# A change to a kernel

A Trainium2 kernel in Tile. Each change is traced through the code before it is run; then its result is given, and at the end why.

## The inputs

From the reference program:

~~~python
D_MODEL = 2048
BATCH = 1
SEQ = 512
DEPTH = 1
N_HEADS = 8
N_KV_HEADS = 2
HEAD_DIM = 128
ATTN_WIDTH = N_HEADS * HEAD_DIM
KV_WIDTH = N_KV_HEADS * HEAD_DIM
Q_BLOCK = 128
ROPE_THETA = 10000.0
ROPE_PAIRS = HEAD_DIM // 4
GRID_W = 64
LRU_WIDTH = D_MODEL // 2
LRU_BLOCKS = 8
LRU_BW = LRU_WIDTH // LRU_BLOCKS
LRU_C = 8.0
CONV_W = 4
CONV_PAD = (2, 1)
MIX_WIDTH = ATTN_WIDTH + LRU_WIDTH
IN_WIDTH = ATTN_WIDTH + 2 * KV_WIDTH + ATTN_WIDTH + 2 * LRU_WIDTH
SPLITS = (ATTN_WIDTH,
          ATTN_WIDTH + KV_WIDTH,
          ATTN_WIDTH + 2 * KV_WIDTH,
          2 * ATTN_WIDTH + 2 * KV_WIDTH,
          2 * ATTN_WIDTH + 2 * KV_WIDTH + LRU_WIDTH)
EPS = 1e-6
kernel_name = "hymba_griffin_axialrope_hybrid_block"
_drawn_inputs = setup_inputs
def setup_inputs(seed: int = 0) -> dict:
    key = jax.random.key(seed)
    ks = jax.random.split(key, 16)
    f32 = jnp.float32
    x = jax.random.normal(ks[0], (BATCH, SEQ, D_MODEL), f32)
    norm_w = 1.0 + 0.02 * jax.random.normal(ks[1], (D_MODEL,), f32)
    w_in = jax.random.normal(ks[2], (D_MODEL, IN_WIDTH), f32) * D_MODEL ** -0.5
    q_norm_w = 1.0 + 0.02 * jax.random.normal(ks[3], (HEAD_DIM,), f32)
    k_norm_w = 1.0 + 0.02 * jax.random.normal(ks[4], (HEAD_DIM,), f32)
    conv_w = jax.random.normal(ks[5], (CONV_W, 1, LRU_WIDTH), f32) * CONV_W ** -0.5
    conv_b = 0.01 * jax.random.normal(ks[6], (LRU_WIDTH,), f32)
    lru_wa = jax.random.normal(ks[7], (2, LRU_BLOCKS, LRU_BW, LRU_BW), f32) * LRU_BW ** -0.5
    lru_ba = 0.01 * jax.random.normal(ks[8], (2, LRU_WIDTH), f32)
    lru_wx = jax.random.normal(ks[9], (2, LRU_BLOCKS, LRU_BW, LRU_BW), f32) * LRU_BW ** -0.5
    lru_bx = 0.01 * jax.random.normal(ks[10], (2, LRU_WIDTH), f32)
    u = jax.random.uniform(ks[11], (2, LRU_WIDTH), f32, minval=0.9, maxval=0.999)
    a0 = u ** (1.0 / LRU_C)
    lru_lambda = jnp.log(a0) - jnp.log1p(-a0)
    attn_norm_w = 1.0 + 0.02 * jax.random.normal(ks[12], (ATTN_WIDTH,), f32)
    lru_norm_w = 1.0 + 0.02 * jax.random.normal(ks[13], (LRU_WIDTH,), f32)
    w_out = jax.random.normal(ks[14], (MIX_WIDTH, D_MODEL), f32) * MIX_WIDTH ** -0.5
    return {"x": x, "norm_w": norm_w, "w_in": w_in, "q_norm_w": q_norm_w, "k_norm_w": k_norm_w,
            "conv_w": conv_w, "conv_b": conv_b, "lru_wa": lru_wa, "lru_ba": lru_ba,
            "lru_wx": lru_wx, "lru_bx": lru_bx, "lru_lambda": lru_lambda,
            "attn_norm_w": attn_norm_w, "lru_norm_w": lru_norm_w, "w_out": w_out}
def setup_inputs(seed=0):
    import zlib
    import numpy as np
    out = dict(_drawn_inputs(seed))
    spreads = {}
    factors = {'norm_w': 3.044,
     'q_norm_w': 7.885,
     'k_norm_w': 7.817,
     'lru_ba': 54.462,
     'lru_bx': 42.226,
     'attn_norm_w': 31.492,
     'lru_norm_w': 29.702,
     'conv_b': 3.218}
    for name, (base, spread) in spreads.items():
        noise = np.random.default_rng([zlib.crc32(name.encode()), seed]).standard_normal(out[name].shape)
        drawn = base * np.exp(spread * noise) if base else spread * noise
        out[name] = __import__('jax').numpy.asarray(drawn.astype(out[name].dtype))
    for name, factor in factors.items():
        out[name] = (out[name] * factor).astype(out[name].dtype)
    return out
~~~

## The kernel

This version passes the check below. Parts that the changes do not touch are left out, as marked.

~~~python
import itertools
from contextlib import ExitStack
import numpy as np
import concourse.bass as bass
import concourse.tile as tile
from concourse import mybir
from concourse._compat import with_exitstack
from concourse.masks import make_identity
F32 = mybir.dt.float32
F32R = mybir.dt.float32r
AF = mybir.ActivationFunctionType
ALU = mybir.AluOpType
AX = mybir.AxisListType
P = 128
SEQ = 512
DM = 2048
KT = DM // P
NT = SEQ // P
HD = 128
NH = 8
NKV = 2
G = NH // NKV
NB = 8
EPS = 1e-6
GRID_W = 64
ROPE_PAIRS = HD // 4
ROPE_THETA = 10000.0
LRU_K2, LRU_B4 = 12, 9
ATT_K2, ATT_B4, ATT_PT = 9, 4, 2
AHEAD = 600
WARM, WARM2 = 10, 4
STEPS = 1, 3
SOON = 40
H = 256
C_Q, C_K, C_GA, C_XR, C_GL = 0, 1024, 1536, 2560, 3584
R_CW, R_CB, R_BA, R_BX, R_LAM, R_AN, R_LN, R_END = 0, 32, 40, 56, 72, 88, 96, 104
@with_exitstack
def hybrid_kernel(
    ctx: ExitStack,
    tc: tile.TileContext,
    x: bass.AP,
    norm_w: bass.AP,
    w_in: bass.AP,
    q_norm_w: bass.AP,
    k_norm_w: bass.AP,
# ... lines 46 to 53 left out
    lru_norm_w: bass.AP,
    w_out: bass.AP,
    rope: bass.AP,
    out: bass.AP,
):
    nc = tc.nc
    xf = x.rearrange("b s d -> (b s) d")
    of = out.rearrange("b s d -> (b s) d")
    pools, order = {}, {"left": [], "right": []}
    def opened(name, side):
        pools[name] = tc.alloc_tile_pool(name=name, bufs=1, side=side, reuse_waits="tile")
        order[side].append(name)
        return pools[name]
    def closed(*names):
        for name in names:
            for side in order.values():
                if side and side[-1] == name:
                    side.pop()
                    pools.pop(name).release()
    cp = opened("cp", "left")
    opened("wr", "left")
    opened("xw", "left")
    opened("end", "right").tile([P, 120], F32, tag="end", name="end")
    hring = opened("hq", "right").ring(8 * 2048, name="hring")
    aring = pools["hq"].ring(8 * 2048, name="aring")
    opened("lru", "right")
    ps = ctx.enter_context(tc.tile_pool(name="ps", bufs=4, space=bass.MemoryType.PSUM))
    dp = ctx.enter_context(tc.tile_pool(name="dp", bufs=1, space=bass.MemoryType.DRAM))
    cnt = [0]
    def nm(s):
        cnt[0] += 1
        return f"{s}_{cnt[0]}"
    def x2():
        return pools["xw"].tile([P, SEQ], F32R, tag="x2", bufs=32, name=nm("x2"))
    def work():
        return ("lru", LRU_K2, LRU_B4) if "lru" in pools else ("att", ATT_K2, ATT_B4)
    def k2(dt=F32, shape=(P, SEQ)):
        pool, n, _ = work()
        return pools[pool].tile(list(shape), dt, tag="k2", bufs=n, name=nm("k2"))
    def b4(dt=F32, shape=(P, 2, SEQ)):
        pool, _, n = work()
        return pools[pool].tile(list(shape), dt, tag="b4", bufs=n, name=nm("b4"))
    def ev():
        for pool, n in (("lru", 4), ("qkv", 8), ("fin", 4)):
            if pool in pools:
                return pools[pool].tile([P, SEQ], F32, tag="ev", bufs=n, name=nm("ev"))
    def pj():
        return ps.tile([P, SEQ], F32, tag="pj", name=nm("pj"))
    def mm():
        return ps.tile([P, SEQ], F32, tag="mm", name=nm("mm"))
    def const(shape, name, dt=F32):
        return cp.tile(list(shape), dt, tag=name, name=name)
    def f(ap):
        return ap.bitcast(F32)
    def mm3(acc, lh, ll, rh, rl, start, stop):
        nc.tensor.matmul(acc, lh, rh, start=start, stop=False)
        nc.tensor.matmul(acc, lh, rl, start=False, stop=False)
        nc.tensor.matmul(acc, ll, rh, start=False, stop=stop)
    ident = const([P, P], "ident")
    ones = const([P, P], "ones")
    nc.vector.memset(ones, 1.0)
    make_identity(nc, ident)
    nhalf = const([P, 48], "nhalf")
    nc.gpsimd.memset(nhalf, -0.5)
    nw_st = const([KT, P], "nw_st")
    vec_st = const([R_END, P], "vec_st")
    def vec_load():
        for lo, src in (
            (R_CW, conv_w.rearrange("t o (n p) -> (t o n) p", p=P)),
            (R_CB, conv_b.rearrange("(n p) -> n p", p=P)),
            (R_BA, lru_ba.rearrange("d (n p) -> (d n) p", p=P)),
            (R_BX, lru_bx.rearrange("d (n p) -> (d n) p", p=P)),
            (R_LAM, lru_lambda.rearrange("d (n p) -> (d n) p", p=P)),
            (R_AN, attn_norm_w.rearrange("(n p) -> n p", p=P)),
            (R_LN, lru_norm_w.rearrange("(n p) -> n p", p=P)),
        ):
            nc.sync.dma_start(vec_st[lo : lo + src.shape[0], :], src)
    nw = const([P, KT], "nw")
    vec = const([P, R_END], "vec")
    def columns(dst, src):
        n = src.shape[0]
        pt = mm()
        nc.tensor.transpose(pt[:, :n], src, ident[:n, :n])
        with tc.high_priority():
            nc.vector.tensor_copy(dst, pt[:, :n])
    def v1(r):
        return vec[:, r : r + 1]
    def wraw(w, r0, c0, queues=(nc.sync,)):
        raw = pools["wr"].tile([P, 2, SEQ], F32, tag="wr", bufs=3, name=nm("wr"))
        src = w[r0 : r0 + 2 * P, c0 : c0 + SEQ].rearrange("(k p) e -> p k e", p=P)
        nk = len(queues)
        for k, queue in enumerate(queues):
            ks = slice(k * 2 // nk, (k + 1) * 2 // nk)
            queue.dma_start(raw[:, ks, :], src[:, ks, :])
            yield raw
    def wraw_first(w, r0, c0, queue):
        raw = pools["wr"].tile([P, 2, SEQ], F32, tag="wr", bufs=3, name=nm("wr"))
        for k, lo, hi in ((0, 0, H), (0, H, SEQ), (1, 0, SEQ)):
            queue.dma_start(raw[:, k, lo:hi], w[r0 + k * P : r0 + (k + 1) * P, c0 + lo : c0 + hi])
            if hi == SEQ:
                yield raw
    turn_of = [0]
    def wsplit(raw, k, rounded=nc.scalar.copy, parts=1):
        turn_of[0] += k
        pool = pools["wx" if "wx" in pools and turn_of[0] % 2 else "xw"]
        hi = pool.tile([P, SEQ], F32R, tag="wh", bufs=4, name=nm("wh"))
        lo = pool.tile([P, SEQ], F32R, tag="wl", bufs=4, name=nm("wl"))
        cols = [slice(n * SEQ // parts, (n + 1) * SEQ // parts) for n in range(parts)]
        for c in cols:
            rounded(hi[:, c], raw[:, k, c])
        for c in cols:
            nc.vector.tensor_sub(lo[:, c], raw[:, k, c], f(hi[:, c]))
        return hi, lo
    def wload(w, r0, c0):
        with tc.high_priority(AHEAD):
            (raw,) = wraw(w, r0, c0)
            return [wsplit(raw, k) for k in range(2)]
    xh, xl = [None] * KT, [None] * KT
    ssq = const([P, NT, KT // 2], "ssq")
    def xload(c, queues=(nc.sync,)):
        xc = b4(shape=(P, NT, 2 * P))
        nk = len(queues)
        for k, queue in enumerate(queues):
            ks = slice(k * 2 * P // nk, (k + 1) * 2 * P // nk)
            cs = slice(c * 2 * P + ks.start, c * 2 * P + ks.stop)
            queue.dma_start(xc[:, :, ks], xf[:, cs].rearrange("(t p) d -> p t d", p=P))
            yield xc
    def xturn(xc, kk, parts=1):
        xh[kk], xl[kk] = x2(), x2()
        n = NT // parts
        for h in range(parts):
# ... lines 185 to 192 left out
            )
    def turned_x(xc, kk, parts=1):
        for rest in list(xturn(xc, kk, parts)):
            rest()
    def xsquare(xc, c):
        for t in range(NT):
            nc.vector.scalar_tensor_tensor(
                xc[:, t, :], xc[:, t, :], 1.0, xc[:, t, :], op0=ALU.mult, op1=ALU.mult,
                accum_out=ssq[:, t, c : c + 1],
            )
    def xchunk(c):
        with tc.high_priority(AHEAD):
            (xc,) = xload(c)
        yield
        with tc.high_priority(AHEAD):
            for k in range(2):
                turned_x(xc, 2 * c + k)
        xsquare(xc, c)
        yield
    def rsqrt_mean(dst, src, n, width):
        nc.gpsimd.tensor_scalar(dst, src, 1.0 / n, EPS, op0=ALU.mult, op1=ALU.add)
        nc.gpsimd.tensor_tensor(dst, dst, nhalf[:, :width], op=ALU.pow)
    rstd = const([P, NT], "rstd")
    rbc = const([P, SEQ], "rbc")
    line_sb = const([NT, P], "line_sb")
    def rows(dst, col):
        pt = mm()
        nc.tensor.transpose(pt[:NT, :P], col, ident)
        nc.vector.tensor_copy(line_sb, pt[:NT, :P])
        line = dp.tile([1, SEQ], F32, tag=nm("line"), bufs=1, name=nm("line"))
        nc.gpsimd.dma_start(line.rearrange("o (t p) -> (o t) p", p=P), line_sb)
        nc.gpsimd.dma_start(dst, line.broadcast_to([P, SEQ]))
    def xstats():
        s = const([P, NT], "xsum")
        nc.vector.reduce_sum(s, ssq, axis=AX.X)
        rsqrt_mean(rstd, s, DM, NT)
        yield
        rows(rbc, rstd)
    def proj_feat(c0, acc, first=None, given={}):
        acc += [pj() for _ in range(4)]
        for c in range(KT // 2):
            if c == 0 and first:
                for k, (wh, wl) in enumerate(first):
                    for j, (w, x_) in enumerate(((wh, xh), (wl, xh), (wh, xl))):
                        for e in range(4):
                            nc.tensor.matmul(
                                acc[e], w[:, e * P : (e + 1) * P], x_[k],
                                start=k == 0 and j == 0, stop=False,
                            )
                            if (j, e) in ((1, 1), (2, 3)):
                                yield c, 2 * k + j - 1
                        if (k, j) == (0, 0):
                            yield None
                continue
            ws = given[c] if c in given else wload(w_in, c * 2 * P, c0)
            for e in range(4):
                es = slice(e * P, (e + 1) * P)
                for k, (wh, wl) in enumerate(ws):
                    kk = 2 * c + k
                    mm3(acc[e], wh[:, es], wl[:, es], xh[kk], xl[kk], kk == 0, kk == KT - 1)
                yield c, e
    def tok_block(acc, w, r0, c0, lh, ll, nk):
        acc += [pj() for _ in range(NT)]
        for c in range(nk // 2):
            ws = wload(w, r0 + c * 2 * P, c0)
            for t in range(NT):
                ts_ = slice(t * P, (t + 1) * P)
                for k, (wh, wl) in enumerate(ws):
                    kk = 2 * c + k
                    mm3(acc[t], lh[kk][:, ts_], ll[kk][:, ts_], wh, wl, kk == 0, kk == nk - 1)
                yield c, t
    def proj_tok(c0, acc):
        yield from tok_block(acc, w_in, 0, c0, xh, xl, KT)
    def weave(fill, chain):
        for n in chain:
            for _ in range(n):
                next(fill, None)
    def drain(fill):
        for _ in fill:
            pass
    c1 = const([P, 2 * NB], "c1")
    c2 = const([P, 2 * NB], "c2")
    def lru_consts():
        lam = vec[:, R_LAM : R_LAM + 2 * NB]
        w = 2 * NB
        a, y, s, s2, acc = (const([P, w], f"lc{j}") for j in range(5))
        nc.vector.tensor_scalar(a, lam, -1.0, None, op0=ALU.mult)
        nc.vector.tensor_tensor(a, a, lam, op=ALU.max)
        nc.scalar.activation(y, a, AF.Exp, scale=-1.0)
        nc.vector.tensor_scalar(s, y, 2.0, None, op0=ALU.add)
        nc.vector.reciprocal(s, s)
        nc.vector.tensor_mul(s, s, y)
        nc.vector.tensor_mul(s2, s, s)
        nc.vector.tensor_scalar(acc, s2, 1.0 / 17, 1.0 / 15, op0=ALU.mult, op1=ALU.add)
        for j in (13, 11, 9, 7, 5, 3, 1):
            nc.vector.tensor_mul(acc, acc, s2)
            nc.vector.tensor_scalar(acc, acc, 1.0 / j, None, op0=ALU.add)
        nc.vector.tensor_mul(acc, acc, s)
        nc.vector.tensor_scalar(a, lam, -1.0, 0.0, op0=ALU.mult, op1=ALU.max)
        nc.vector.scalar_tensor_tensor(a, acc, 2.0, a, op0=ALU.mult, op1=ALU.add)
        nc.vector.tensor_scalar(c1, a, -8.0, None, op0=ALU.mult)
        nc.vector.tensor_scalar(c2, a, -4.0, None, op0=ALU.mult)
    hp, ap_ = [None] * (NB // 2), [None] * (NH // 2)
    sums = {}
    def evac_bc(acc):
        res = []
        with tc.high_priority():
            for a in acc:
                e = ev()
                nc.vector.tensor_mul(e, a, rbc)
                res.append(e)
        return res
    gate_maps = {}
    def gate_loads(half):
        for n in range(4 * half, 4 * half + 4):
            gr = k2(shape=(P, 4, P))
            with tc.high_priority(AHEAD):
                nc.sync.dma_start(gr[:, 0:2, :], lru_wa[:, n].rearrange("d c e -> c d e"))
                nc.sync.dma_start(gr[:, 2:4, :], lru_wx[:, n].rearrange("d c e -> c d e"))
            yield gr
    def lru_half(half, acc):
        grs = gate_maps.pop(half, None) or list(gate_loads(half))
        xrs = evac_bc(acc)
        for b in range(0, 4, 2):
            bs = slice(b, b + 2)
            steps = ((6, 4, 8, 4), (10, 5, 8, 5))[half][bs]
            yield from lru_pair(4 * half + b, xrs[bs], grs[bs], steps, 99 if half and b else 0)
    def lru_pair(n0, xrs, grs, steps, rest):
# ... lines 321 to 370 left out
        for b, n in enumerate((n0, n0 + 1)):
# ... lines 372 to 379 left out
            if b == 0:
                hp[n // 2] = hring.tile([P, 2, SEQ], F32, name=nm("hs"))
            nc.vector.tensor_add(hp[n // 2][:, b, :], i[:, 0, :], i[:, 1, :])
    def lru_squares():
        hsum = pools["rot"].tile([P, 2, SEQ], F32, tag="hsum", name="hsum")
        nc.scalar.activation(hsum, hp[0], AF.Square)
        for pair in hp[1:]:
            yield 2
            sq = pools["rot"].tile([P, 2, SEQ], F32, tag="hsq", bufs=1, name=nm("hsq"))
            nc.scalar.activation(sq, pair, AF.Square)
            nc.vector.tensor_add(hsum, hsum, sq)
        nc.vector.tensor_add(hsum[:, 0, :], hsum[:, 0, :], hsum[:, 1, :])
        sums["l"] = [hsum[:, 0, :]]
    def rope_consts():
        rq, rk = (pools["rope"].tile([P, NT, 2, HD], F32, name=n, tag=n) for n in ("rq", "rk"))
        for dst, src, sc in ((rk, k_norm_w, 1.0), (rq, q_norm_w, HD**-0.5)):
# ... lines 396 to 407 left out
    def evac_tok(acc, tile_of):
        res = []
        with tc.high_priority():
            for t in range(NT):
                e = tile_of()
                nc.scalar.activation(e, acc[t], AF.Identity, scale=rstd[:, t : t + 1])
                res.append(e)
        return res
    def norm_rope(es, nh, tab):
        es = [e[:, : nh * HD].rearrange("p (h d) -> p h d", d=HD) for e in es]
        rs = []
        for e in es:
            r = pools["rot"].tile([P, nh], F32, tag=f"rr{nh}", bufs=NT, name=nm("rr"))
            for h in range(nh):
                sq = pools["rot"].tile([P, HD], F32, tag="sh", bufs=1, name=nm("sh"))
                nc.scalar.activation(sq, e[:, h, :], AF.Square, accum_out=r[:, h : h + 1])
            rsqrt_mean(r, r, HD, nh)
            rs.append(r)
        for t, (e, r) in enumerate(zip(es, rs)):
            sq = pools["rot"].tile([P, nh, HD], F32, tag="sq", bufs=2, name=nm("sq"))
            nc.vector.tensor_mul(e, e, r[:, :, None].broadcast_to([P, nh, HD]))
            for s in range(2):
                nc.vector.tensor_mul(
                    sq.rearrange("p h (a s d) -> p h a s d", s=2, d=32)[:, :, :, s, :],
                    e.rearrange("p h (a s d) -> p h a s d", s=2, d=32)[:, :, :, 1 - s, :],
                    tab[:, t, 1, :].rearrange("p (a s d) -> p a s d", s=2, d=32)[:, None, :, s, :]
                    .broadcast_to([P, nh, 2, 32]),
                )
            nc.vector.tensor_mul(e, e, tab[:, t, 0, :][:, None, :].broadcast_to([P, nh, HD]))
            nc.vector.tensor_add(e, e, sq)
        return es
    kth, ktl = [None] * NKV, [None] * NKV
    vh = [None] * NT
    vl = [None] * NT
    def turn(rot, h):
        pt = mm()
        for t in range(NT):
            nc.tensor.transpose(pt[:, t * P : (t + 1) * P], rot[t][:, h, :], ident)
        return pt
    def split_ps(pt, hi, lo):
        nc.scalar.copy(hi, pt)
        nc.vector.tensor_sub(lo, pt, f(hi))
    def kv(es):
        rot = norm_rope(es, NKV, rk)
        yield 20
        opened("wx", "right")
        for t in range(NT):
            vv = es[t][:, NKV * HD :]
            vt = pools["qkv"].tile([P, 2, NKV * HD], F32R, tag="v", bufs=NT, name=nm("v"))
            vh[t], vl[t] = vt[:, 0, :], vt[:, 1, :]
            nc.scalar.copy(vh[t], vv)
            nc.vector.tensor_sub(vl[t], vv, f(vh[t]))
        yield from lru_squares()
        for h in range(NKV):
            yield (16, 4)[h]
            kt = pools["qkv"].tile([P, 2, SEQ], F32R, tag="kt", bufs=NKV, name=nm("kt"))
            kth[h], ktl[h] = kt[:, 0, :], kt[:, 1, :]
            split_ps(turn(rot, h), kth[h], ktl[h])
        r = group_rstd(sums["l"], "r_l", NB * P)
        yield 4
        rows(gbc, r)
    def turned(rot, h):
        q = b4(F32R)
        soon(split_ps, turn(rot, h), q[:, 0, :], q[:, 1, :])
        return q[:, 0, :], q[:, 1, :]
    def weights(q, g, t):
        qh, ql = q
        tt = slice(t * P, (t + 1) * P)
        sc = mm()
        mm3(sc, qh[:, tt], ql[:, tt], kth[g], ktl[g], True, True)
        return soon(softmax, sc)
    def soon(what, *given):
        with tc.high_priority(SOON):
            return what(*given)
    def softmax(sc):
        mx = pools["att"].tile([P, 1], F32, tag="mx", bufs=16, name=nm("mx"))
        nc.vector.tensor_reduce(mx, sc, axis=AX.X, op=ALU.max, negate=True)
        p = k2()
        sm = pools["att"].tile([P, 1], F32, tag="sm", bufs=16, name=nm("sm"))
        nc.scalar.activation(p, sc, AF.Exp, bias=mx, accum_out=sm)
        nc.vector.reciprocal(sm, sm)
        nc.gpsimd.tensor_scalar(p, p, sm, 0.0, op0=ALU.mult, op1=ALU.add)
        return p
    def turn_weights(p, t, pth, ptl):
        tt = slice(t * P, (t + 1) * P)
        pt = mm()
        for s in range(NT):
            nc.tensor.transpose(pt[:, s * P : (s + 1) * P], p[:, s * P : (s + 1) * P], ident)
        p3 = pt.rearrange("p (s q) -> p s q", q=P)
        soon(split_ps, p3, pth[:, :, tt], ptl[:, :, tt])
    def values(h, pth, ptl):
        gs = slice(h // G * HD, (h // G + 1) * HD)
        o = mm()
        for s in range(NT):
            mm3(o, vh[s][:, gs], vl[s][:, gs], pth[:, s, :], ptl[:, s, :], s == 0, s == NT - 1)
        if h % 2 == 0:
            ap_[h // 2] = aring.tile([P, 2, SEQ], F32, name=nm("av"))
        av, asum = ap_[h // 2][:, h % 2, :], sums["a"]
        nc.vector.tensor_copy(av, o)
        if h == 0:
            nc.scalar.activation(asum, av, AF.Square)
        else:
            sq = k2()
            nc.scalar.activation(sq, av, AF.Square)
            nc.gpsimd.tensor_add(asum, asum, sq)
    def attention(rots):
        qs, ps_, pts = {h: turned(rots[0], h) for h in range(2)}, {}, {}
        yield 13
        for d in range(2 * NH + 3):
            h, half = divmod(d - 4, 2)
            if h >= 0 and half == 0:
                values(h, *pts.pop(h))
            h, half = divmod(d - 2, 2)
            if 0 <= h < NH:
                if half == 0:
                    pts[h] = [
                        pools["att"].tile([P, NT, SEQ], F32R, tag="pt", bufs=ATT_PT, name=nm("pt"))
                        for _ in range(2)
                    ]
                for t in (2 * half, 2 * half + 1):
                    turn_weights(ps_.pop((h, t)), t, *pts[h])
            h, half = divmod(d, 2)
            if h < NH:
                if half == 1 and h + 2 < NH:
                    qs[h + 2] = turned(rots[(h + 2) // G], (h + 2) % G)
                for e, t in enumerate((2 * half, 2 * half + 1)):
                    ps_[h, t] = weights(qs[h], h // G, t)
                    yield STEPS[e]
            elif d < 2 * NH + 2:
                yield sum(STEPS)
            else:
                yield 0
    def gate(gs, pairs, row, sig):
        for e, g in enumerate(gs):
            if e == 0 or sig is not k2:
                ss = [sig() for _ in gs] if sig is k2 else [sig()]
                for s, src in zip(ss, gs if sig is k2 else [g]):
                    nc.scalar.activation(s, src, AF.Silu)
            s = ss[e] if sig is k2 else ss[0]
            yield 4
            dst = pairs[e // 2][:, e % 2, :]
            nc.vector.scalar_tensor_tensor(
                dst, dst, v1(row + e), s, op0=ALU.mult, op1=ALU.mult
            )
    def fin_s(shape=(P, SEQ)):
        return pools["fin"].tile(list(shape), F32, tag="s", bufs=2, name=nm("s"))
    def group_rstd(src, name, n):
        pr = mm()
        for t in range(NT):
            for k, part in enumerate(src):
                nc.tensor.matmul(
                    pr[:, t : t + 1], part[:, t * P : (t + 1) * P], ones[:, 0:1],
                    start=k == 0, stop=k == len(src) - 1,
                )
        r = const([P, NT], name)
        nc.vector.tensor_copy(r, pr[:, :NT])
        rsqrt_mean(r, r, n, NT)
        return r
    gbc = const([P, SEQ], "gbc")
    def normed(pair):
        nc.vector.tensor_mul(pair, pair, gbc[:, None, :].broadcast_to([P, 2, SEQ]))
    P1, Q6, Q5, Q7, P2, Q3, Q4 = (0, 0), (5, 5), (4, 3), (3, 4), (2, 2), (6, 1), (1, 6)
    def halves(t):
        return t.rearrange("p k (j e) -> p (k j) e", e=H)
    def combine(src, op):
        res = pools["fin"].tile([P, 4, H], F32, tag="t4", bufs=2, name=nm("t4"))
# ... lines 574 to 583 left out
    def seven(src, op, hi, lo):
        src = halves(src)
        res = combine(src, op)
        yield
        for to, part in ((slice(0, 3), src[:, 1:4]), (slice(3, 7), res)):
            nc.scalar.copy(hi[:, to], part)
            nc.vector.tensor_sub(lo[:, to], part, f(hi[:, to]))
            yield
    def kept(pool, n=7):
        return [pool.tile([P, n, H], F32R, tag=t, bufs=1, name=t) for t in (nm("mh"), nm("ml"))]
    mixed = [[(NH + 2 * q) * P, None] for q in range(4)] + [[2 * q * P, None] for q in range(4)]
    NW, WF = 7, 3
    wn = [0]
    def operand(src):
        i = wn[0] % NW
        wn[0] += 1
        pool = pools["fin" if i < WF else "out"]
        hi, lo = (
            pool.tile([P, SEQ], F32R, tag=f"{t}{i}", bufs=1, name=nm(t)) for t in ("oh", "ol")
        )
        nc.scalar.copy(hi, src)
        nc.vector.tensor_sub(lo, src, f(hi))
        return hi, lo
    def load(src):
        tag, n = ("rw", 10) if "out" in pools else ("wr", 3)
        pool = pools["out" if "out" in pools else "wr"]
        raw = pool.tile([P, SEQ], F32, tag=tag, bufs=n, name=nm(tag))
        nc.sync.dma_start(raw, src)
        return raw
    def blk(i, k, j):
        r0 = mixed[i][0] + k * P
        return w_out[r0 : r0 + P, j * SEQ : (j + 1) * SEQ]
    TA, TB, TC, TD = range(4)
    tsum = [
        [dp.tile([P, 2, SEQ], F32, tag=f"ts{c}{k}", bufs=1, name=nm("ts")) for k in range(4)]
        for c in range(4)
    ]
    def sums_in_dram():
        def two(c, k, j):
            r0 = mixed[2 * c][0]
            w = w_out[r0 : r0 + 4 * P, j * SEQ : (j + 1) * SEQ]
            return w.rearrange("(n k p) e -> p k n e", k=2, p=P)[:, k]
        def put(c, t, src):
            nc.gpsimd.dma_start(tsum[c][t], src)
        def add(c, t, src):
            nc.gpsimd.dma_start(tsum[c][t], src, accum_op=ALU.add)
        for c0 in (0, 2):
            cs = (c0, c0 + 1)
            for c in cs:
                yield put(c, TA, two(c, 0, 1))
                yield put(c, TB, two(c, 1, 0))
            for c in cs:
                yield add(c, TA, two(c, 0, 0))
                yield add(c, TB, two(c, 0, 0))
            for c in cs:
                yield put(c, TC, tsum[c][TA])
            for c in cs:
                yield add(c, TC, two(c, 1, 0))
            for c in cs:
                yield put(c, TD, tsum[c][TC])
            for c in cs:
                yield add(c, TD, two(c, 1, 1))
    def out_loads(g, second, i):
        add = nc.vector.tensor_add
        if g == 0:
            t = [tsum[i // 2][k][:, i % 2, :] for k in range(4)]
            for src in (
                (blk(i, 1, 1), blk(i, 1, 0), t[TD]) if second else (blk(i, 0, 1), t[TC], t[TA], t[TB])
            ):
                yield load(src)
        elif not second:
            b12, b11, b21 = load(blk(i, 0, 3)), load(blk(i, 0, 2)), load(blk(i, 1, 2))
            yield b12
            add(b12, b12, b11)
            kept_c[i] = aring.tile([P, SEQ], F32, name=nm("tc"))
            add(kept_c[i], b12, b21)
            add(b11, b11, b21)
            yield kept_c[i]
            yield b12
            yield b11
        else:
            b22, b21 = load(blk(i, 1, 3)), load(blk(i, 1, 2))
            yield b22
            add(kept_c[i], kept_c[i], b22)
            yield b21
            yield kept_c[i]
    kept_c = {}
    PASS = (((0, "P1"), (5, "Q6"), (4, "Q5"), (3, "Q7")), ((2, "P2"), (6, "Q3"), (1, "Q4")))
    TAIL, PIECES, LAST_USE = 2, 13, 22
    def uses():
        for g in range(2):
            for second in range(2):
                ops = len(PASS[second])
                for i in range(8 - TAIL):
                    for k in range(ops):
                        yield g, second, k, i
                for k in range(ops):
                    for i in range(8 - TAIL, 8):
                        yield g, second, k, i
    order_ = list(uses())
    ready, src_of, todo_ = {}, {}, [0]
    def prepare(upto):
        while todo_[0] < min(upto, len(order_)):
            g, second, k, i = use = order_[todo_[0]]
            todo_[0] += 1
            if (g, second, i) not in src_of:
                src_of[g, second, i] = out_loads(g, second, i)
            ready[use] = operand(next(src_of[g, second, i]))
    def residual(g):
        for t in range(NT):
            nc.sync.dma_start(xts[g][t], xf[t * P : (t + 1) * P, 2 * g * SEQ : 2 * (g + 1) * SEQ])
    def residual_tiles():
        return [
            pools["out"].tile([P, 2 * SEQ], F32, tag="xt", bufs=NT, name=nm("xt")) for _ in range(NT)
        ]
    def store(g, t, j, part=slice(0, SEQ), queue=None):
        cs = slice(j * SEQ + part.start, j * SEQ + part.stop)
        os_ = slice(2 * g * SEQ + cs.start, 2 * g * SEQ + cs.stop)
        (queue or nc.gpsimd).dma_start(of[t * P : (t + 1) * P, os_], xts[g][t][:, cs])
    xts = {}
    def outputs(work):
        bank, tmp, at, held, kept_back = {}, {}, [0], [], []
        def take(key):
            bank[key] = pj() if at[0] % 8 >= 4 else mm()
            at[0] += 1
            return bank[key]
        def tm(tag, s):
            tmp[tag, s] = fin_ev()
            return tmp[tag, s]
        def fin_ev():
            return pools["fin"].tile([P, SEQ], F32, tag="ev", bufs=4, name=nm("ev"))
        def done(g, name, s, half=None):
            xt = xts[g]
            b00, b01 = xt[s][:, :SEQ], xt[s][:, SEQ:]
# ... lines 718 to 742 left out
            else:
                hs = slice(half * H, (half + 1) * H)
                v.tensor_add(b01[:, hs], bank[name, s, half][:, :H], b01[:, hs])
                store(g, s, 1, hs, (nc.sync, nc.scalar)[half])
        def mult(use, s, half=None):
            g, second, k, i = use
            a, name = PASS[second][k]
# ... lines 750 to 787 left out
    ctx.enter_context(tc.manual_schedule(engines={mybir.EngineType.PE}))
    a1, a2, a3, a4, a5 = [], [], [], [], []
    warm, wv = mm(), ones.bitcast(mybir.dt.bfloat16)
    def busy(n):
        for _ in range(n):
            nc.tensor.matmul(warm[:, : 2 * P], wv[:, :P], wv, start=True, stop=True)
# ... lines 794 to 796 left out
    s1.enter_context(tc.manual_schedule(engines={mybir.EngineType.SP}))
    s2 = ExitStack()
    s2.enter_context(
        tc.manual_schedule(engines={mybir.EngineType.Activation, mybir.EngineType.DVE})
# ... lines 801 to 804 left out
        xs, ws = xload(0, queues), wraw_first(w_in, 0, C_XR, nc.sync)
        nc.scalar.dma_start(nw_st, norm_w.rearrange("(k p) -> k p", p=P))
        xc, raw = next(xs), next(ws)
# ... lines 808 to 819 left out
    for step in proj_feat(C_XR, a1, first, given):
        if step is None:
            with tc.high_priority():
                first.append(wsplit(raw, 1))
                turned_x(xc, 1)
            xsquare(xc, 0)
            next(next(loads), None)
            given[1] = wload(w_in, 2 * P, C_XR)
            continue
        c, e = step
        if (e == 0 or e == 2) and c:
            next(next(loads, iter(())), None)
        if (e, c) == (2, 0) or (e == 1 and c) or (e, c) in ((3, 1), (3, 2)):
            next(next(turns, iter(())), None)
        if (c, e) == (1, 2):
            given[2] = wload(w_in, 4 * P, C_XR)
            s2.close()
        if (c, e) == (2, 3):
            vec_load()
        if (c, e) == (5, 3):
            columns(vec, vec_st)
        if c == KT // 2 - 2 and e in (0, 1):
            with tc.high_priority():
                next(stats, None)
            gate_maps.setdefault(0, []).extend(itertools.islice(maps, 2))
    s1.close()
    lru_consts()
    jobs = sums_in_dram()
    fill = proj_feat(C_XR + SEQ, a2)
    weave(fill, lru_half(0, a1))
    drain(fill)
    rq, rk = rope_consts()
    kvs = []
    def kv_proj():
        yield from proj_tok(C_K, a3)
        kvs.extend(
            evac_tok(
                a3, lambda: pools["rope"].tile([P, SEQ], F32, tag="kv", bufs=NT, name=nm("kv"))
            )
        )
    weave(kv_proj(), lru_half(1, a2))
    closed("lru")
    opened("rot", "left")
    opened("qkv", "right")
    rots = []
    def q_proj(c0, acc):
        yield from proj_tok(c0, acc)
        rots.append(norm_rope(evac_tok(acc, ev), G, rq))
    def both():
        yield from q_proj(C_Q, a4)
        yield from q_proj(C_Q + SEQ, a5)
    fill = both()
    weave(fill, kv(kvs))
    drain(fill)
    closed("rot", "rope", "wx")
    sums["a"] = pools["qkv"].tile([P, SEQ], F32, tag="asum", name="asum")
    opened("att", "right")
    late = []
    def gates():
        todo = iter(())
        for n, (c0, row) in enumerate(((C_GL, R_LN), (C_GL + SEQ, R_LN + 4), (C_GA, R_AN))):
            acc, wait = [], 8 * (n > 0)
            for k, _ in enumerate(proj_feat(c0, acc)):
                if 32 * n + k >= 16 and k % 2 == 0:
                    next(jobs, None)
                if n == 0 and k >= 16 and k % 4 == 0:
                    normed(hp[k // 4 - 4])
                if wait == 0:
                    wait = next(todo, 99)
                wait -= 1
                yield
            if n < 2:
                todo = gate(evac_bc(acc), hp[2 * n : 2 * n + 2], row, k2)
            else:
                late.extend(evac_bc(acc))
    fill = gates()
    with tc.manual_schedule(engines={mybir.EngineType.Pool}):
        weave(fill, attention(rots))
        for _ in range(6):
            next(fill)
    r = group_rstd([sums["a"]], "r_a", NH * HD)
    closed("att", "qkv")
    opened("fin", "right")
    for _ in range(3):
        next(fill)
    rows(gbc, r)
    def build(i, pair, where):
        mixed[i][1] = hi, lo = where(7)
        return seven(pair, ALU.subtract, hi, lo)
    for q in range(4):
        for _ in range(2):
            next(fill, None)
        drain(build(q, hp[q], lambda n: kept(pools["fin"])))
    drain(fill)
    def later():
        for pair in ap_[:2]:
            normed(pair)
        yield 6
        todo = gate(late, ap_[:2], R_AN, fin_s)
        for _ in range(3):
            yield next(todo)
        drain(
            build(4, ap_[0], lambda n: [hring.tile([P, n, H], F32R, name=nm(t)) for t in ("mh", "ml")])
        )
        yield from todo
        for pair in ap_[2:]:
            normed(pair)
    acc = []
    fill = proj_feat(C_GA + SEQ, acc)
    weave(fill, later())
    drain(fill)
    gs = evac_bc(acc)
    with tc.high_priority(AHEAD):
        prepare(2)
    closed("xw", "wr")
    opened("out", "left")
    last_mixed = [kept(pools["out"]) for _ in range(3)]
    with tc.high_priority(AHEAD):
        prepare(NW - 1)
    xts[0] = residual_tiles()
    def last_gates():
        yield from build(5, ap_[1], lambda n: last_mixed[0])
        for i in (6, 7):
            for e in range(2):
                k = 2 * (i - 6) + e
                sg, dst = fin_s(), ap_[i - 4][:, e, :]
                nc.scalar.activation(sg, gs[k], AF.Silu)
                nc.vector.scalar_tensor_tensor(
                    dst, dst, v1(R_AN + 4 + k), sg, op0=ALU.mult, op1=ALU.mult
                )
                yield
            yield from build(i, ap_[i - 4], lambda n: last_mixed[i - 5])
    with tc.manual_schedule(
        engines={mybir.EngineType.Activation, mybir.EngineType.DVE, mybir.EngineType.SP}
# ... lines 954 to 957 left out
def _rope_table():
    s = np.arange(SEQ)
    row = (s // GRID_W).astype(np.float32)
    col = (s % GRID_W).astype(np.float32)
    ex = -np.arange(ROPE_PAIRS, dtype=np.float32) / np.float32(ROPE_PAIRS)
    inv = np.power(np.float32(ROPE_THETA), ex).astype(np.float32)
    ar, ac = row[:, None] * inv[None, :], col[:, None] * inv[None, :]
    cos = [np.cos(ar), np.cos(ar), np.cos(ac), np.cos(ac)]
    sin = [-np.sin(ar), np.sin(ar), -np.sin(ac), np.sin(ac)]
    return np.stack([np.concatenate(cos, 1), np.concatenate(sin, 1)], 1).astype(np.float32)
_INS = [
# ... lines 969 to 971 left out
def kernel(**inputs):
# ... lines 973 to 977 left out
    for name, a in given + [("rope", _rope_table())]:
        arrays[f"in_{name}_dram"] = a
        args.append(
            nc.dram_tensor(
# ... lines 982 to 984 left out
    args.append(nc.dram_tensor("out_0_dram", (1, SEQ, DM), F32, kind="ExternalOutput").ap())
# ... lines 986 to 990 left out
~~~

## The check

Each version is built for the chip and then run in the instruction-level simulator with its race detector on. The run must end, and the outputs must be finite and agree with the reference within bounds. A version can fail by a data race, a semaphore race, a deadlock, NaN or inf, wrong values, a read of memory that it has not written, or a refusal by the build. The simulator fills memory that was never written with NaN and refuses most reads of bytes that still belong to an earlier tile. Tile gives a tile its slot at its first write; tiles of one tag take their slots in the order in which the code first writes them, while other ready work may be reordered; a deadlock over slots is found when the kernel is built. The race detector takes semaphore waits and drains, with what follows from them, as order. Queue order serves between TensorE's matmuls and transposes, except in the row-tile case below; on another engine it does not order a compute instruction's write after an earlier compute instruction's read, whatever the distance. It also counts as data races, when nothing orders them, two engines on one PSUM bank and 32-partition quadrant, reads included; two matmuls from different row tiles of one tiling mode into one bank and quadrant; and two Pool instructions in which different Q7 cores both read or both write the same 16 partitions, the cores being counted from each operand's start partition. A wait on an engine's compute instruction covers its earlier compute instructions. Most reads of SBUF or PSUM bytes last written under another tensor's name are refused, padding included.

## Change 1, to the kernel above

~~~diff
--- before.py
+++ after.py
@@ -26,11 +26,12 @@
 ROPE_PAIRS = HD // 4
 ROPE_THETA = 10000.0
 LRU_K2, LRU_B4 = 12, 9
-ATT_K2, ATT_B4, ATT_PT = 9, 4, 2
+ATT_K2, ATT_B4, ATT_PT = 7, 3, 2
 AHEAD = 600
 WARM, WARM2 = 10, 4
 STEPS = 1, 3
 SOON = 40
+XS_FIRST = 2
 H = 256
 C_Q, C_K, C_GA, C_XR, C_GL = 0, 1024, 1536, 2560, 3584
 R_CW, R_CB, R_BA, R_BX, R_LAM, R_AN, R_LN, R_END = 0, 32, 40, 56, 72, 88, 96, 104
@@ -94,7 +95,7 @@
         pool, _, n = work()
         return pools[pool].tile(list(shape), dt, tag="b4", bufs=n, name=nm("b4"))
     def ev():
-        for pool, n in (("lru", 4), ("qkv", 8), ("fin", 4)):
+        for pool, n in (("lru", 4), ("qkv", 10), ("fin", 4)):
             if pool in pools:
                 return pools[pool].tile([P, SEQ], F32, tag="ev", bufs=n, name=nm("ev"))
     def pj():
@@ -115,7 +116,8 @@
     make_identity(nc, ident)
     nhalf = const([P, 48], "nhalf")
     nc.gpsimd.memset(nhalf, -0.5)
-    nw_st = const([KT, P], "nw_st")
+    nw_st = k2(shape=(KT, P))
+    marks = [const([P, 16], f"mark{n}") for n in range(8)]
     vec_st = const([R_END, P], "vec_st")
     def vec_load():
         for lo, src in (
@@ -228,6 +230,16 @@
         rsqrt_mean(rstd, s, DM, NT)
         yield
         rows(rbc, rstd)
+    jobs, job_of = {}, [0]
+    def paced(ws):
+        if "all" in jobs:
+            wl = ws[1][1]
+            for _ in range(2 if job_of[0] % 5 == 3 else 1):
+                m = marks[job_of[0] % len(marks)]
+                job_of[0] += 1
+                nc.vector.tensor_copy(m[:, 0:1], f(wl[:, 0:1]))
+                nc.gpsimd.tensor_copy(m[:, 8:9], m[:, 0:1])
+                next(jobs["all"], None)
     def proj_feat(c0, acc, first=None, given={}):
         acc += [pj() for _ in range(4)]
         for c in range(KT // 2):
@@ -245,6 +257,7 @@
                             yield None
                 continue
             ws = given[c] if c in given else wload(w_in, c * 2 * P, c0)
+            paced(ws)
             for e in range(4):
                 es = slice(e * P, (e + 1) * P)
                 for k, (wh, wl) in enumerate(ws):
@@ -255,6 +268,7 @@
         acc += [pj() for _ in range(NT)]
         for c in range(nk // 2):
             ws = wload(w, r0 + c * 2 * P, c0)
+            paced(ws)
             for t in range(NT):
                 ts_ = slice(t * P, (t + 1) * P)
                 for k, (wh, wl) in enumerate(ws):
@@ -447,6 +461,7 @@
     def split_ps(pt, hi, lo):
         nc.scalar.copy(hi, pt)
         nc.vector.tensor_sub(lo, pt, f(hi))
+    r_lru = []
     def kv(es):
         rot = norm_rope(es, NKV, rk)
         yield 20
@@ -463,9 +478,7 @@
             kt = pools["qkv"].tile([P, 2, SEQ], F32R, tag="kt", bufs=NKV, name=nm("kt"))
             kth[h], ktl[h] = kt[:, 0, :], kt[:, 1, :]
             split_ps(turn(rot, h), kth[h], ktl[h])
-        r = group_rstd(sums["l"], "r_l", NB * P)
-        yield 4
-        rows(gbc, r)
+        r_lru.append(group_rstd(sums["l"], "r_l", NB * P))
     def turned(rot, h):
         q = b4(F32R)
         soon(split_ps, turn(rot, h), q[:, 0, :], q[:, 1, :])
@@ -503,7 +516,7 @@
         if h % 2 == 0:
             ap_[h // 2] = aring.tile([P, 2, SEQ], F32, name=nm("av"))
         av, asum = ap_[h // 2][:, h % 2, :], sums["a"]
-        nc.vector.tensor_copy(av, o)
+        nc.scalar.copy(av, o)
         if h == 0:
             nc.scalar.activation(asum, av, AF.Square)
         else:
@@ -512,7 +525,7 @@
             nc.gpsimd.tensor_add(asum, asum, sq)
     def attention(rots):
         qs, ps_, pts = {h: turned(rots[0], h) for h in range(2)}, {}, {}
-        yield 13
+        yield 4
         for d in range(2 * NH + 3):
             h, half = divmod(d - 4, 2)
             if h >= 0 and half == 0:
@@ -534,7 +547,7 @@
                     ps_[h, t] = weights(qs[h], h // G, t)
                     yield STEPS[e]
             elif d < 2 * NH + 2:
-                yield sum(STEPS)
+                yield 2
             else:
                 yield 0
     def gate(gs, pairs, row, sig):
@@ -618,15 +631,23 @@
         [dp.tile([P, 2, SEQ], F32, tag=f"ts{c}{k}", bufs=1, name=nm("ts")) for k in range(4)]
         for c in range(4)
     ]
-    def sums_in_dram():
-        def two(c, k, j):
-            r0 = mixed[2 * c][0]
-            w = w_out[r0 : r0 + 4 * P, j * SEQ : (j + 1) * SEQ]
-            return w.rearrange("(n k p) e -> p k n e", k=2, p=P)[:, k]
+    gsum = [
+        [dp.tile([P, 2, SEQ], F32, tag=f"gs{c}{k}", bufs=1, name=nm("gs")) for k in range(4)]
+        for c in range(4)
+    ]
+    dsum = [dp.tile([P, 4, 2, H], F32, tag=f"ds{c}", bufs=1, name=nm("ds")) for c in range(4)]
+    def two_of(w, r0, c0, k):
+        w = w[r0 : r0 + 4 * P, c0 : c0 + SEQ]
+        return w.rearrange("(n k p) e -> p k n e", k=2, p=P)[:, k]
+    def two_out(c, k, j):
+        return two_of(w_out, mixed[2 * c][0], j * SEQ, k)
+    def two_gl(c, k, j):
+        return two_of(w_in, 4 * c * P, C_GL + j * SEQ, k)
+    def sums_in_dram(sum_, two):
         def put(c, t, src):
-            nc.gpsimd.dma_start(tsum[c][t], src)
+            nc.gpsimd.dma_start(sum_[c][t], src)
         def add(c, t, src):
-            nc.gpsimd.dma_start(tsum[c][t], src, accum_op=ALU.add)
+            nc.gpsimd.dma_start(sum_[c][t], src, accum_op=ALU.add)
         for c0 in (0, 2):
             cs = (c0, c0 + 1)
             for c in cs:
@@ -636,13 +657,22 @@
                 yield add(c, TA, two(c, 0, 0))
                 yield add(c, TB, two(c, 0, 0))
             for c in cs:
-                yield put(c, TC, tsum[c][TA])
+                yield put(c, TC, sum_[c][TA])
             for c in cs:
                 yield add(c, TC, two(c, 1, 0))
             for c in cs:
-                yield put(c, TD, tsum[c][TC])
+                yield put(c, TD, sum_[c][TC])
             for c in cs:
                 yield add(c, TD, two(c, 1, 1))
+    def x_sums(i):
+        z, d = zs[i % 2], ds_[i % 2]
+        for k in range(2):
+            nc.vector.tensor_add(z[:, k, :], f(xh[2 * i + k]), f(xl[2 * i + k]))
+        src, a = halves(z), nc.vector.tensor_tensor
+        a(d[:, 0:2], src[:, 0:1].broadcast_to([P, 2, H]), src[:, 1:3], op=ALU.subtract)
+        a(d[:, 2], src[:, 1], d[:, 1], op=ALU.subtract)
+        a(d[:, 3], src[:, 3], d[:, 2], op=ALU.subtract)
+        nc.gpsimd.dma_start(dsum[i // 2][:, :, i % 2, :], d)
     def out_loads(g, second, i):
         add = nc.vector.tensor_add
         if g == 0:
@@ -844,7 +874,14 @@
             gate_maps.setdefault(0, []).extend(itertools.islice(maps, 2))
     s1.close()
     lru_consts()
-    jobs = sums_in_dram()
+    zs, ds_ = ([aring.tile([P, 4 * H], F32, name=nm(t)) for _ in range(2)] for t in ("z", "d"))
+    zs = [z.rearrange("p (k t) -> p k t", k=2) for z in zs]
+    ds_ = [d.rearrange("p (k t) -> p k t", k=4) for d in ds_]
+    s3 = ExitStack()
+    s3.enter_context(tc.manual_schedule(engines={mybir.EngineType.Pool}))
+    for i in range(XS_FIRST):
+        x_sums(i)
+    jobs["all"] = itertools.chain(sums_in_dram(gsum, two_gl), sums_in_dram(tsum, two_out))
     fill = proj_feat(C_XR + SEQ, a2)
     weave(fill, lru_half(0, a1))
     drain(fill)
@@ -867,35 +904,150 @@
         rots.append(norm_rope(evac_tok(acc, ev), G, rq))
     def both():
         yield from q_proj(C_Q, a4)
-        yield from q_proj(C_Q + SEQ, a5)
+        for n, _ in enumerate(q_proj(C_Q + SEQ, a5)):
+            if n % 4 == 3 and n // 4 + XS_FIRST < KT // 2:
+                x_sums(n // 4 + XS_FIRST)
+            yield
     fill = both()
     weave(fill, kv(kvs))
     drain(fill)
+    s3.close()
     closed("rot", "rope", "wx")
     sums["a"] = pools["qkv"].tile([P, SEQ], F32, tag="asum", name="asum")
     opened("att", "right")
-    late = []
+    late, halves_of, per_step = [], {}, []
+    draws = [aring.tile([P, 2, H], F32, name=nm("draw")) for _ in range(2)]
+    PRODUCTS = (
+        ("P1", (0, 1), (0, 1)), ("Q6", 2, TC), ("P2", (1, 1), (1, 1)), ("Q5", 1, TA),
+        ("Q3", 3, (1, 0)), ("Q7", 0, TB), ("Q4", (1, 0), TD),
+    )
+    def product_done(name, banks):
+        v, t = nc.vector, halves_of
+        with tc.high_priority():
+            for s, bank in enumerate(banks):
+                if name == "P1":
+                    t["a", s] = ev()
+                    nc.scalar.copy(t["a", s], bank)
+                elif name == "Q6":
+                    t["b", s] = ev()
+                    v.tensor_sub(t["b", s], bank, t["a", s])
+                elif name == "P2":
+                    v.tensor_add(t["a", s], bank, t["a", s])
+                elif name == "Q5":
+                    t["c", s] = ev()
+                    v.tensor_add(t["c", s], bank, t["b", s])
+                elif name == "Q3":
+                    t["d", s] = ev()
+                    v.tensor_add(t["d", s], bank, t["c", s])
+                elif name == "Q7":
+                    v.tensor_add(t["c", s], bank, t["c", s])
+                    v.tensor_add(t["b", s], bank, t["b", s])
+                else:
+                    v.tensor_sub(t["b", s], bank, t["b", s])
+    def gl_units(banks):
+        nd = 0
+        for name, left, right in PRODUCTS:
+            for c in range(4):
+                with tc.high_priority(AHEAD):
+                    raw = pools["wr"].tile([P, 2, SEQ], F32, tag="wr", bufs=3, name=nm("wr"))
+                    nc.sync.dma_start(
+                        raw, gsum[c][right] if isinstance(right, int) else two_gl(c, *right)
+                    )
+                    if isinstance(left, int):
+                        draw = draws[nd % 2]
+                        nd += 1
+                        nc.sync.dma_start(draw, dsum[c][:, left])
+                        dh, dl = (
+                            pools["att"].tile([P, 2, H], F32R, tag=t, bufs=2, name=nm(t))
+                            for t in ("dh", "dl")
+                        )
+                        nc.scalar.copy(dh, draw)
+                        nc.vector.tensor_sub(dl, draw, f(dh))
+                    ws = [wsplit(raw, n) for n in range(2)]
+                for n, (wh, wl) in enumerate(ws):
+                    i = 2 * c + n
+                    for s, bank in enumerate(banks):
+                        if isinstance(left, int):
+                            lh, ll = (t[:, n, s * P : (s + 1) * P] for t in (dh, dl))
+                        else:
+                            k, t = left
+                            ts_ = slice(t * H + s * P, t * H + (s + 1) * P)
+                            lh, ll = xh[2 * i + k][:, ts_], xl[2 * i + k][:, ts_]
+                        mm3(bank, lh, ll, wh, wl, i == 0, i == KT // 2 - 1)
+                    if i == KT // 2 - 1:
+                        product_done(name, banks)
+                    yield name if i == KT // 2 - 1 else None
+    def ga_units(part, res, banks):
+        for c in range(KT // 2):
+            with tc.high_priority(AHEAD):
+                raw = pools["wr"].tile([P, 2, SEQ], F32, tag="wr", bufs=3, name=nm("wr"))
+                src = w_in[c * 2 * P : (c + 1) * 2 * P, C_GA + part * H : C_GA + (part + 1) * H]
+                nc.sync.dma_start(raw[:, :, :H], src.rearrange("(k p) e -> p k e", p=P))
+                wh, wl = (
+                    pools["xw"].tile([P, SEQ], F32R, tag=t, bufs=4, name=nm(t)) for t in ("wh", "wl")
+                )
+                wh, wl = (t.rearrange("p (k e) -> p k e", k=2) for t in (wh, wl))
+                nc.scalar.copy(wh, raw[:, :, :H])
+                nc.vector.tensor_sub(wl, raw[:, :, :H], f(wh))
+            for e, bank in enumerate(banks):
+                es = slice(e * P, (e + 1) * P)
+                for k in range(2):
+                    kk = 2 * c + k
+                    mm3(
+                        bank, wh[:, k, es], wl[:, k, es], xh[kk], xl[kk], kk == 0, kk == KT - 1
+                    )
+                if c == KT // 2 - 1 and e == 1:
+                    res.extend(evac_bc(banks))
+                yield None
+    def lru_gates(j):
+        tiles = [halves_of[n, s] for n in (("c", "d"), ("b", "a"))[j] for s in range(2)]
+        for t, tile_ in enumerate(tiles):
+            nc.scalar.activation(tile_, tile_, AF.Silu, scale=rstd[:, t : t + 1])
+        yield
+        for t, tile_ in enumerate(tiles):
+            nc.scalar.activation(tile_, tile_, AF.Identity, scale=r_lru[0][:, t : t + 1])
+        yield
+        for m in range(4):
+            pt = mm()
+            for t, tile_ in enumerate(tiles):
+                nc.tensor.transpose(
+                    pt[:, t * P : (t + 1) * P], tile_[:, m * P : (m + 1) * P], ident
+                )
+            dst = hp[2 * j + m // 2][:, m % 2, :]
+            nc.vector.scalar_tensor_tensor(
+                dst, dst, v1(R_LN + 4 * j + m), pt, op0=ALU.mult, op1=ALU.mult
+            )
+            yield
+    def heads_gates(res):
+        for g in res:
+            nc.scalar.activation(g, g, AF.Silu)
+        yield
+        for e, g in enumerate(res):
+            dst = ap_[0][:, e, :]
+            nc.vector.scalar_tensor_tensor(
+                dst, dst, v1(R_AN + e), g, op0=ALU.mult, op1=ALU.mult
+            )
+            yield
+    PLAN = "uuuuG" "uuuuG" "uuuuG" "uuGuuG" "uuGuuG" "uuuuG" "uuuu" "HHHHHHHH"
     def gates():
+        early, b = [], [pj() for _ in range(4)]
+        units = {"u": gl_units(b[:2]), "G": ga_units(0, early, b[2:]), "H": ga_units(1, late, b[2:])}
         todo = iter(())
-        for n, (c0, row) in enumerate(((C_GL, R_LN), (C_GL + SEQ, R_LN + 4), (C_GA, R_AN))):
-            acc, wait = [], 8 * (n > 0)
-            for k, _ in enumerate(proj_feat(c0, acc)):
-                if 32 * n + k >= 16 and k % 2 == 0:
-                    next(jobs, None)
-                if n == 0 and k >= 16 and k % 4 == 0:
-                    normed(hp[k // 4 - 4])
-                if wait == 0:
-                    wait = next(todo, 99)
-                wait -= 1
-                yield
-            if n < 2:
-                todo = gate(evac_bc(acc), hp[2 * n : 2 * n + 2], row, k2)
+        for n, unit in enumerate(itertools.chain.from_iterable((u, u) for u in PLAN)):
+            done = next(units[unit])
+            if n % 3 == 0:
+                next(jobs["all"], None)
+            if done == "Q4":
+                todo = itertools.chain(todo, lru_gates(1))
+            elif unit == "G" and len(early) == 2 and n == PLAN.rindex("G") * 2 + 1:
+                todo = itertools.chain(lru_gates(0), heads_gates(early))
             else:
-                late.extend(evac_bc(acc))
+                next(todo, None)
+            yield
     fill = gates()
     with tc.manual_schedule(engines={mybir.EngineType.Pool}):
         weave(fill, attention(rots))
-        for _ in range(6):
+        for _ in range(8):
             next(fill)
     r = group_rstd([sums["a"]], "r_a", NH * HD)
     closed("att", "qkv")
@@ -915,9 +1067,8 @@
         for pair in ap_[:2]:
             normed(pair)
         yield 6
-        todo = gate(late, ap_[:2], R_AN, fin_s)
-        for _ in range(3):
-            yield next(todo)
+        todo = gate(late, ap_[1:2], R_AN + 2, fin_s)
+        yield next(todo)
         drain(
             build(4, ap_[0], lambda n: [hring.tile([P, n, H], F32R, name=nm(t)) for t in ("mh", "ml")])
         )
~~~

### Trace

**1. The diff, hunk by hunk.**
- Constants: ATT_K2 9→7, ATT_B4 4→3, `XS_FIRST = 2`.
- `ev()` gets 10 slots in pool "qkv" (was 8).
- `nw_st` becomes a `k2` tile of "lru"; eight `marks` [P,16] in cp.
- `paced` puts a DVE copy, a Pool copy and one SWDGE job, or two of each, after a weight load, in `proj_feat` and `tok_block`.
- `kv` keeps `r_lru` and no longer writes `gbc`.
- `av` is evacuated by ScalarE; `attention` yields 4 first, and 2 per late step.
- DRAM tiles `gsum` and `dsum`; `sums_in_dram` takes a target and a source; `x_sums` is new.
- z, d and `draws` come from `aring`; Pool is manual from `lru_consts` to the end of q.
- GL is computed by seven products; GA by `ga_units`; gating by `lru_gates` and `heads_gates`, under PLAN.
- `later` gates only `ap_[1:2]`.

**2. Do the seven products give the matrix product?** Write A11, A12 for tokens 0–255 with even and odd K blocks, A21, A22 for the later tokens. `halves(z)` orders src as A11, A21, A12, A22. So d0=A11−A21, d1=A11−A12, d2=A21−A11+A12, d3=A22−d2. The DRAM sums are TA=B11+B12, TB=B11+B21, TC=TA+B21, TD=TC+B22.
P1 is left (0,1), right (0,1): A21·B12. P2=A22·B22, so a=C22.
b=Q6−P1; c=Q5+b=A21B11+A21B21−A11B21+A12B21. Adding Q3=d3·B21 gives d=A21B11+A22B21=C21. Adding Q7 to c gives A11B11+A12B21=C11. b+Q7=−A11B12+A12(B11+B12+B21), and Q4 minus that is A11B12+A12B22=C12.
`lru_gates(0)` takes (c,d), j=0, tokens in order; `lru_gates(1)` takes (b,a). Q3 reads c before Q7 alters it. The algebra holds.

**3. Do the K blocks line up?** `two_of` selects rows (4c+2n+k)P; the left side is `xh[2*i+k]` with i=2c+n, and `dsum[i//2][:, :, i%2, :]` is read as `dsum[c][:, left]`, n second. Same blocks. C_GL+1024=4608 equals IN_WIDTH, so the slice ends in bounds.

**4. Can a `next(...)` run out?** PLAN has 28 u, 8 G and 8 H, doubled: 56, 16, 16. `gl_units` yields 7·4·2=56 and each `ga_units` 16. Total is 88 steps. `attention` asks 4+16·4+2·2=72, then 8 makes 80, then `next(fill)` three times makes 83. No StopIteration; the later `next(fill, None)` calls have defaults.

**5. Is everything in "att" and "qkv" finished at step 80, when they close?** `rindex("G")`=31, so `todo` is set at n=63, with 24 u characters, or six products, done: c and d are final. n=64–69 run the six parts of `lru_gates(0)`; n=70 the Silu of `heads_gates`. Q4 completes at n=71 and `lru_gates(1)` is chained. n=72, 73 gate heads 0 and 1; n=74–79 run all six parts of `lru_gates(1)`. That is step 80 exactly. Only H remains, and its `late` tiles come from "fin" at step 88.

**6. Ten ev slots: does any wait on a later release?** q fills slots 0–7. P1 takes 8, 9. Q6 ends at n=17 and needs slots 0, 1, held by `rots[0]`; its last `turned` (h=3) is emitted at d=3, after 16 steps, so before. Q5 ends at n=39: slots 2, 3. Q3 ends at n=51: slots 4, 5 of `rots[1]`, whose last `turned` (h=7) comes at d=11, after 48 steps. `early` at n=63 gets 6, 7. Each release precedes its wait in code and PE order.

**7. Smaller att tags.** b4 holds q of h, h+1 and h+2: three, and q of h−1 was last used at d=2h−1. k2: at most four p live after `turn_weights`, plus one `sq`; seven suffice.

**8. The ring.** 16 KiB: z, z, d, d at 4 KiB each fill it. Then both draws lie over z0, av0 over z1, av1 and av2 over the d tiles, av3 over the draws. First writes: draws at n=10 and n=12, av0 after 20 steps, so order matches. `x_sums(7)` is emitted at n=23 of the second q projection, before any of this. av3 is written at d=16 (after 68 steps); the draws' last reader, Q7, is emitted by n=61. No cycle. `kept_c` later follows over av0 onward, after `build(4)`.

**9. Jobs.** Each generator yields 32. `paced` issues five per four calls; 32 calls before `gates` give 40, so all of `gsum` is written before `gl_units` reads it. The other 24 come at n=0,3,…,69, before `out_loads`. `dsum` is fully written by i=7. Tile tracks these as tiles; the Trainium skill's DMA page says a dependent DMA must wait on the earlier one's completion semaphore, and Tile emits that wait for put followed by add.

**10. Marks.** The DVE write of `m[:, 0:1]` on reuse must wait for the earlier Pool read of it, and the next Pool copy waits for that DVE write, so the Pool writes of `m[:, 8:9]` are ordered by semaphores too. `wl` is written by `wsplit` before `paced` reads it.

**11. Space, att phase, bytes per partition outside cp.** wr 12288, xw 81920, end 480, hq 32768; qkv: v 8192, kt 8192, ev 20480, asum 2048; att: k2 14336, b4 12288, pt 16384, dh/dl 8192, mx/sm 1024. Sum 218592. The unchanged last phase: end 480, hq 32768; fin: s 4096, t4 8192, ev 8192, kept 57344, operands 12288; out: kept 43008, operands 16384, rw 20480, xt 16384. Sum 219616, which already fits beside the same cp. In cp, 512 bytes of `nw_st` are exchanged for 512 of marks. So att fits with 1024 to spare below that.

**12. Operand legality and PSUM.** Each `product_done` op and the `lru_gates` multiplication has one PSUM input, as the Trainium skill's PSUM page requires of VectorE; Pool touches only SBUF. Four pj tiles are four banks, so `start` in one group clears no other. `mm` tiles in `lru_gates` are evacuated at once.

**13. Gating and norms.** `r_lru` is applied per token before the transpose, replacing `normed(hp)`. `ap_[0]` gets heads 0 and 1 after `values(1)` (d=6) took its squares, then `normed` once. `late` holds heads 2 and 3, row R_AN+2, `ap_[1:2]`: consistent. `gbc` is first written by `rows(gbc, r)` before `normed`.

**14. `nw_st`.** "lru" is open when `k2` is called and the scalar DMA writes all 16 rows. Its reader stands in left-out lines.

**15. Weighing.** No fault found. The riskiest new access is the reuse of q's ev slots by b and d; it closes on `qs[h + 2] = turned(...)` being emitted at steps 16 and 48, before n=17 and n=51. The forecast is a pass, with residual risk in slot scheduling under the manual Pool order.

Verdict before the run: it passes the check (chance of passing: 80 in 100).

### Result

The version passed the check. It also gave the right result on a Trainium2 chip.

## Why change 1 passed

A near version deadlocked:

~~~text
DeadlockException: Deadlock detected!
Tile ev_620_3028 (needed by I-3029, InstTensorTensor from kernel.py::933) is waiting for a slot of tag 'ev' of pool 'qkv' (bufs=10); all of that tag's slots are held by ev_426_2174, ev_427_2176, ev_428_2178, ev_429_2180, ev_503_2617, ev_504_2619, ev_505_2621, ev_506_2623, ev_559_2814, ev_560_2816.
Tile dh_734_3491 (needed by I-3493, InstTensorCopy from kernel.py::964) is waiting for a slot of tag 'dh' of pool 'att' (bufs=2); all of that tag's slots are held by dh_691_3318, dh_712_3401.
[cut]
~~~

From that version to this one:

~~~diff
--- before.py
+++ after.py
@@ -30,5 +30,5 @@
 AHEAD = 600
 WARM, WARM2 = 10, 4
-STEPS = (1, 3), (1, 2)
+STEPS = 1, 3
 SOON = 40
 XS_FIRST = 2
@@ -526,5 +526,5 @@
     def attention(rots):
         qs, ps_, pts = {h: turned(rots[0], h) for h in range(2)}, {}, {}
-        yield 10
+        yield 4
         for d in range(2 * NH + 3):
             h, half = divmod(d - 4, 2)
@@ -546,7 +546,7 @@
                 for e, t in enumerate((2 * half, 2 * half + 1)):
                     ps_[h, t] = weights(qs[h], h // G, t)
-                    yield STEPS[half][e]
+                    yield STEPS[e]
             elif d < 2 * NH + 2:
-                yield 3
+                yield 2
             else:
                 yield 0
@@ -945,6 +945,6 @@
                 else:
                     v.tensor_sub(t["b", s], bank, t["b", s])
-    def gl_units():
-        banks, nd = [pj(), pj()], 0
+    def gl_units(banks):
+        nd = 0
         for name, left, right in PRODUCTS:
             for c in range(4):
@@ -978,6 +978,5 @@
                         product_done(name, banks)
                     yield name if i == KT // 2 - 1 else None
-    def ga_units(part, res):
-        banks = [pj(), pj()]
+    def ga_units(part, res, banks):
         for c in range(KT // 2):
             with tc.high_priority(AHEAD):
@@ -1032,6 +1031,6 @@
     PLAN = "uuuuG" "uuuuG" "uuuuG" "uuGuuG" "uuGuuG" "uuuuG" "uuuu" "HHHHHHHH"
     def gates():
-        early = []
-        units = {"u": gl_units(), "G": ga_units(0, early), "H": ga_units(1, late)}
+        early, b = [], [pj() for _ in range(4)]
+        units = {"u": gl_units(b[:2]), "G": ga_units(0, early, b[2:]), "H": ga_units(1, late, b[2:])}
         todo = iter(())
         for n, unit in enumerate(itertools.chain.from_iterable((u, u) for u in PLAN)):
~~~

The place most easily broken is the ten-slot tag "ev". Eight slots hold q, two take P1's `t["a", s]`, so Q6's `t["b", s] = ev()` must wait for a tile of `rots[0]`. That tile is freed only after the last `turned` of `rots[0]`, head 3, emitted at d=3.

By PLAN, P1 is n=0–7, G is 8–9, Q6 is 10–17. Here `yield 4` and `STEPS = 1, 3` run 4+3·4=16 steps before d=3, so the transposes precede the step n=17.

The near version had `yield 10` and `STEPS = (1, 3), (1, 2)`: 10+4+3+4=21 steps, so Q6's subtraction is emitted before head 3's transposes. Its message lists ten holders of "ev", by their numbers eight q tiles plus P1's two (`ev_559_2814`, `ev_560_2816`), and an InstTensorTensor of line 933 waiting; counted back from the hunk header `@@ -945,6 +945,6 @@`, line 933 is Q6's `v.tensor_sub`. PE order is manual: later matmuls need that bank evacuated, and the freeing transposes stand behind them. The waiting `dh` is likely a consequence.

The deciding rule comes from code and message: a slot's release must not stand, in PE order, behind work that needs the slot. The second gate holds too: head 7 after 48 steps, Q3 ending at n=51. Changing the yields without the bank hunks was not run.

The trace in hindsight. The forecast was right. Step 6 decided it: "after 16 steps" against Q6 ending at n=17, and 48 against 51. Both recount correctly, and the near version's 21 shows how narrow the first margin is. The algebra, the 88 steps, the 64 jobs, and the sums 218592 and 219616 recount as stated. Step 14 rested on left-out lines for the reader of `nw_st`; the pass settles that doubt, and the slot-scheduling doubt in step 15, for this version.

To carry over. When matmul work is woven into an attention loop and reuses slots still holding q, count the steps drawn before the last transpose of each q group against the step whose evacuation needs that slot. With a manual PE order the transpose must come before the next matmul into the bank that this evacuation frees (here P2's first, n=20, which the near version's 21 steps had already drawn).
